# A change to a kernel

A Trainium2 kernel in Tile. Each change is traced through the code before it is run; then its result is given, and at the end why.

## The inputs

From the reference program:

~~~python
D_MODEL = 1024
BATCH = 1
SEQ = 512
DEPTH = 1
N_META = 16
A_HEADS = 4
A_DK = 64
A_DV = 2 * A_DK
B_HEADS = 4
B_DQ = 128
B_DC = 256
B_DV = 128
IDX_HEADS = 8
IDX_DIM = 64
IDX_TOPK_MAX = 256
REL_BUCKETS = 32
REL_MAX_DIST = 128
N_BIAS_HEADS = A_HEADS + B_HEADS
D_FF = 2816
Q_BLOCK = 128
EPS = 1e-6
A_SCALE = A_DK ** -0.5
B_SCALE = B_DC ** -0.5
IN_SIZES = (
    A_HEADS * 2 * A_DK,
    A_HEADS * 2 * A_DK,
    A_HEADS * A_DV,
    B_HEADS * B_DQ,
    B_DC,
    IDX_HEADS * IDX_DIM,
    IDX_DIM,
    IDX_HEADS,
)
N_IN = sum(IN_SIZES)
IN_SPLITS = [int(v) for v in np.cumsum(IN_SIZES)[:-1]]
D_MIX = A_HEADS * A_DV + B_HEADS * B_DV
kernel_name = 'hymba_diffattn_dsa_macaron'
_drawn_inputs = setup_inputs
def setup_inputs(seed: int = 0) -> dict:
    key = jax.random.key(seed)
    ks = jax.random.split(key, 32)
    f32 = jnp.float32
    def nrm(k, shape, scale):
        return jax.random.normal(k, shape, f32) * scale
    def gain(k, shape):
        return 1.0 + 0.02 * jax.random.normal(k, shape, f32)
    L = DEPTH
    return {
        'x': nrm(ks[0], (BATCH, SEQ, D_MODEL), 1.0),
        'meta_tokens': nrm(ks[1], (N_META, D_MODEL), 1.0),
        'rel_bias': nrm(ks[2], (REL_BUCKETS, N_BIAS_HEADS), 0.1),
        'ffn1_norm': gain(ks[3], (L, D_MODEL)),
        'ffn1_w_gate': nrm(ks[4], (L, D_MODEL, D_FF), D_MODEL ** -0.5),
        'ffn1_w_up': nrm(ks[5], (L, D_MODEL, D_FF), D_MODEL ** -0.5),
        'ffn1_w_down': nrm(ks[6], (L, D_FF, D_MODEL), D_FF ** -0.5),
        'mix_norm': gain(ks[7], (L, D_MODEL)),
        'w_in': nrm(ks[8], (L, D_MODEL, N_IN), D_MODEL ** -0.5),
        'a_q_norm': gain(ks[9], (L, A_DK)),
        'a_k_norm': gain(ks[10], (L, A_DK)),
        'a_lambda_q1': nrm(ks[11], (L, A_DK), 0.1),
        'a_lambda_k1': nrm(ks[12], (L, A_DK), 0.1),
        'a_lambda_q2': nrm(ks[13], (L, A_DK), 0.1),
        'a_lambda_k2': nrm(ks[14], (L, A_DK), 0.1),
        'a_subln': gain(ks[15], (L, A_DV)),
        'b_kv_norm': gain(ks[16], (L, B_DC)),
        'b_w_uk': nrm(ks[17], (L, B_HEADS, B_DQ, B_DC), B_DQ ** -0.5),
        'b_q_norm': gain(ks[18], (L, B_DC)),
        'b_w_uv': nrm(ks[19], (L, B_HEADS, B_DC, B_DV), B_DC ** -0.5),
        'w_out': nrm(ks[20], (L, D_MIX, D_MODEL), D_MIX ** -0.5),
        'ffn2_norm': gain(ks[21], (L, D_MODEL)),
        'ffn2_w_gate': nrm(ks[22], (L, D_MODEL, D_FF), D_MODEL ** -0.5),
        'ffn2_w_up': nrm(ks[23], (L, D_MODEL, D_FF), D_MODEL ** -0.5),
        'ffn2_w_down': nrm(ks[24], (L, D_FF, D_MODEL), D_FF ** -0.5),
    }
def setup_inputs(seed=0):
    import zlib
    import numpy as np
    out = dict(_drawn_inputs(seed))
    spreads = {}
    factors = {'ffn1_norm': 4.708,
     'mix_norm': 2.72,
     'a_q_norm': 5.233,
     'a_k_norm': 5.195,
     'a_lambda_k2': 3.114,
     'a_subln': 36.935,
     'b_kv_norm': 8.0,
     'b_q_norm': 8.0,
     'ffn2_norm': 22.063,
     'rel_bias': 5.934,
     'a_lambda_k1': 2.895}
    for name, (base, spread) in spreads.items():
        noise = np.random.default_rng([zlib.crc32(name.encode()), seed]).standard_normal(out[name].shape)
        drawn = base * np.exp(spread * noise) if base else spread * noise
        out[name] = __import__('jax').numpy.asarray(drawn.astype(out[name].dtype))
    for name, factor in factors.items():
        out[name] = (out[name] * factor).astype(out[name].dtype)
    return out
~~~

## The kernel

This version passes the check below. Parts that the changes do not touch are left out, as marked.

~~~python
import math
from contextlib import ExitStack
import numpy as np
import concourse.bass as bass
import concourse.tile as tile
from concourse import mybir
from concourse.act_sets import SETS
from concourse.masks import make_identity
from concourse._compat import with_exitstack
F32 = mybir.dt.float32
F32R = mybir.dt.float32r
AF = mybir.ActivationFunctionType
OP = mybir.AluOpType
AX = mybir.AxisListType
P = 128
D = 1024
KC = D // P
DFF = 2816
NF = DFF // P
SEQ = 512
META = 16
T = SEQ + META
NQ = SEQ // P
A_H = 4
DK = 64
B_H = 4
DC = 256
I_H = 8
I_D = 64
TOPK = min(256, SEQ // 4)
EPS = 1e-6
BIG = 1e30
BUCKETS = 32
MAX_DIST = 128
ETAB = T + P
LOG_EXP = [i for i, x in enumerate(SETS) if x.name == "natural_log_exp_and_others"][0]
LAM_INIT = 0.8 - 0.6 * math.exp(-0.3 * 0)
WSLOT = 4 * 264
MARK = lambda label: None
O_QA, O_KA, O_VA, O_QB, O_CKV, O_IQ, O_IK, O_IW = 0, 512, 1024, 1536, 2048, 2304, 2816, 2880
G_F1, G_MIX, G_F2, G_SUB, G_BQ, G_AQ, G_AK, G_N = 0, 8, 16, 24, 25, 27, 28, 29
def f32(ap):
    return ap.bitcast(F32)
def kts(t):
    return META + P * (t + 1)
class Weights:
    def __init__(self, nc, pool, blocks):
        self.nc, self.pool, self.blocks = nc, pool, blocks
        self.raw, self.parts = {}, {}
        self.low = nc.vector
        self.limit = len(blocks)
        self.nload = self.nconv = self.nget = 0
    def load(self):
        i = self.nload
        if i >= min(len(self.blocks), self.limit):
            return
        self.nload += 1
        b = self.blocks[i]
        t = self.pool.tile([P, WSLOT], F32, tag="raw", bufs=3, name=f"wr{i}")
        self.nc.sync.dma_start(t[:, : b.shape[1]], b)
        self.raw[i] = t
    def conv(self, low=None):
        i = self.nconv
        if i >= len(self.blocks):
            return
        while self.nload <= i:
            self.load()
        self.nconv += 1
        n = self.blocks[i].shape[1]
        r = self.raw.pop(i)
        hi = self.pool.tile([P, WSLOT], F32R, tag="whi", bufs=2, name=f"wh{i}")
        lo = self.pool.tile([P, WSLOT], F32R, tag="wlo", bufs=2, name=f"wl{i}")
        self.nc.scalar.activation(hi[:, :n], r[:, :n], AF.Copy)
        (low or self.low).tensor_sub(lo[:, :n], r[:, :n], f32(hi[:, :n]))
        self.parts[i] = (hi, lo)
        self.load()
    def get(self, ahead=True):
        i = self.nget
        self.nget += 1
        while self.nconv <= i:
            self.conv()
        if ahead:
            while self.nconv <= i + 1 and self.nconv < len(self.blocks):
                self.conv()
        return self.parts.pop(i)
@with_exitstack
def layer(ctx: ExitStack, tc: tile.TileContext, xT, gcols, kvg, lamv, rel, onehot,
          w1g, w1u, w1d, w2g, w2u, w2d, win_t, win_n, win_c, uk, uv, wo, out, dbg=None):
    nc = tc.nc
    PE, V, A, G = nc.tensor, nc.vector, nc.scalar, nc.gpsimd
    ctx.enter_context(tc.manual_schedule())
    pool = ctx.enter_context(tc.tile_pool(name="sb", bufs=1))
    wpool = ctx.enter_context(tc.tile_pool(name="wts", bufs=1))
    small = ctx.enter_context(tc.tile_pool(name="small", bufs=4))
    pp = ctx.enter_context(tc.tile_pool(name="ps", bufs=1, space=bass.MemoryType.PSUM))
    dram = ctx.enter_context(tc.tile_pool(name="dram", bufs=1, space=bass.MemoryType.DRAM))
    def pa(name):
        return pp.tile([P, 2, 512], F32, tag="pa", bufs=3, name=name)
    def pb(name):
        return pp.tile([P, 512], F32, tag="pb", bufs=2, name=name)
    def dump(name, ap):
        if dbg and name in dbg:
            nc.sync.dma_start(dbg[name], ap)
    h = pool.tile([P, KC, T], F32, name="h")
    hg = pool.tile([P, 2 * KC * T], F32R, name="hg")
    hgh = hg[:, : KC * T].rearrange("p (c t) -> p c t", c=KC)
    hgl = hg[:, KC * T:].rearrange("p (c t) -> p c t", c=KC)
    AR = pool.tile([P, 2 * NF * T + 32], F32R, name="AR")
    FA = pool.tile([P, 6624], F32, name="FA")
    R = pool.tile([P, T], F32, name="R")
    sqr = pool.tile([P, 2, T], F32R, name="sqr")
    Rn = pool.tile([P, 5], F32, name="Rn")
    score_off = [0, 144, 144 + 272, 144 + 272 + 400]
    scores = [FA[:, score_off[t]: score_off[t] + kts(t)] for t in range(NQ)]
    sqs, vv = FA[:, 0:T], FA[:, T: 2 * T]
    TT = [FA[:, 1344 + i * T: 1344 + (i + 1) * T] for i in range(2)]
    tmp = [FA[:, 2400 + i * T: 2400 + (i + 1) * T] for i in range(6)]
    TB = [FA[:, 5568 + i * T: 5568 + (i + 1) * T] for i in range(2)]
    blocks = []
# ... lines 120 to 128 left out
    blocks += [uk, uv]
    n_before_wo = len(blocks)
    blocks += [wo[m] for m in range(KC)]
    for wg, wu, wd in ((w2g, w2u, w2d),):
        for f in range(NF):
            blocks += [wg[f], wu[f]]
        for m in range(KC):
            blocks += [wd[m][:, 0:1024], wd[m][:, 1024:2048], wd[m][:, 2048:2816]]
    ws = Weights(nc, wpool, blocks)
    gc = pool.tile([P, G_N], F32, name="gc")
    nc.sync.dma_start(gc, gcols)
    ws.load()
    for m in range(KC):
        nc.scalar.dma_start(h[:, m, :], xT[:, m, :])
    ws.load()
    ident = pool.tile([P, P], F32, name="ident")
    make_identity(nc, ident)
    onesr = pool.tile([P, P], F32R, name="onesr")
    epst = pool.tile([P, 1], F32, name="epst")
    G.memset(epst, EPS)
    onef = TT[0]
    V.memset(onef[:, :P], 1.0)
    V.tensor_copy(onesr, onef[:, :P])
    def rsqrt_start(o, ss, n):
        A.activation(o, ss, AF.Ln, scale=1.0 / n, bias=epst)
        A.activation(o, o, AF.Exp, scale=-0.5)
    def rsqrt_refine(o, ss, n, w):
        V.scalar_tensor_tensor(w, ss, n * EPS, o, op0=OP.add, op1=OP.mult)
        V.scalar_tensor_tensor(w, w, -0.5 / n, o, op0=OP.mult, op1=OP.mult)
        V.scalar_tensor_tensor(o, w, 1.5, o, op0=OP.add, op1=OP.mult)
    def rsqrt_small(ss, n):
        shp = [P, ss.shape[1]]
        y = small.tile(shp, F32, tag=f"ry{shp[1]}", bufs=2, name="ry")
        w = small.tile(shp, F32, tag=f"rw{shp[1]}", bufs=2, name="rw")
        rsqrt_start(y, ss, n)
        rsqrt_refine(y, ss, n, w)
        return y
    def log_exp_tables():
        A.add_instruction(mybir.InstLoadActFuncSet(
            act_func_set_id=LOG_EXP, name=nc.get_next_instruction_name(),
            engine=mybir.EngineType.Activation, ins=[], outs=[]))
    def halves(ap, n):
        return ap.rearrange("p (a b) -> p a b", a=2) if n > 512 else ap
    def split_h(m, goff, c0):
        g = gc[:, goff + m: goff + m + 1]
        A.activation(hgh[:, m, c0:], h[:, m, c0:], AF.Copy, scale=g)
        V.scalar_tensor_tensor(hgl[:, m, c0:], h[:, m, c0:], g, f32(hgh[:, m, c0:]),
                               op0=OP.mult, op1=OP.subtract)
        if m == 0:
            A.activation(sqs[:, c0:], h[:, m, c0:], AF.Square)
        else:
            t = TT[m % 2]
            A.activation(t[:, c0:], h[:, m, c0:], AF.Square)
            G.tensor_add(sqs[:, c0:], sqs[:, c0:], t[:, c0:])
    def rms_total(goff, c0):
        A.activation(sqr[:, 0, c0:], sqs[:, c0:], AF.Copy)
        V.tensor_sub(sqr[:, 1, c0:], sqs[:, c0:], f32(sqr[:, 0, c0:]))
        n = T - c0
        ps = pa("rms")
        if goff != G_F1:
            log_exp_tables()
        if n > 512:
            for i in range(2):
                for k in range(2):
                    PE.matmul(ps[:, i, : T // 2], onesr, sqr[:, k, i * (T // 2): (i + 1) * (T // 2)],
                              start=(k == 0), stop=(k == 1))
            src = ps[:, :, : T // 2]
        else:
            for k in range(2):
                PE.matmul(ps[:, 0, :n], onesr, sqr[:, k, c0:], start=(k == 0), stop=(k == 1))
            src = ps[:, 0, :n]
        Rv = halves(R[:, c0:], n)
        rsqrt_start(Rv, src, D)
        rsqrt_refine(Rv, src, D, halves(TT[0][:, c0:], n))
    kvgt = pool.tile([P, DC], F32, name="kvgt")
    lam = pool.tile([P, 1], F32, name="lam")
    gk = pool.tile([P, 1], F32, name="gk")
    gb = pool.tile([P, 2], F32, name="gb")
    gs = pool.tile([P, 1], F32, name="gs")
    dtab = dram.tile([I_H + 1, ETAB], F32, name="dtab")
    drep = dram.tile([I_H + 1, P, ETAB], F32, name="drep")
    oh = FA[:, 5568: 5568 + ETAB]
    rb = small.tile([BUCKETS + 1, I_H + 1], F32, tag="rb", bufs=1, name="rb")
# ... lines 212 to 216 left out
    G.dma_start(kvgt, bass.AP(tensor=kvg.tensor, offset=kvg.offset, ap=[[0, P], [1, DC]]))
    G.dma_start(lt, bass.AP(tensor=lamv.tensor, offset=lamv.offset, ap=[[0, P], [DK, 4], [1, DK]]))
    def mixer_constants():
        lsum = small.tile([P, 2], F32, tag="lsum", bufs=1, name="lsum")
        V.tensor_mul(lt[:, 0:2, :], lt[:, 0:2, :], lt[:, 2:4, :])
        V.reduce_sum(lsum, lt[:, 0:2, :], axis=AX.X)
        lexp = small.tile([P, 2], F32, tag="lexp", bufs=1, name="lexp")
# ... lines 224 to 229 left out
    def bias_table():
# ... lines 231 to 238 left out
        G.dma_start(drep, bass.AP(tensor=dtab.tensor, offset=dtab.offset,
                                  ap=[[ETAB, I_H + 1], [0, P], [1, ETAB]]))
    def load_bias(dst, hd):
        G.dma_start(dst, bass.AP(tensor=drep.tensor, offset=drep.offset + hd * P * ETAB + P - 1,
                                 ap=[[ETAB - 1, P], [1, T]]))
    def bias_win(tt, t):
        return tt[:, P * (NQ - 1 - t): T]
    log_exp_tables()
# ... lines 247 to 250 left out
    def ffn(goff_next, c0, after_first, post_extra):
        n = T - c0
        gh, gl = AR[:, : NF * T], AR[:, NF * T: 2 * NF * T]
        gh = gh.rearrange("p (c t) -> p c t", c=NF)
        gl = gl.rearrange("p (c t) -> p c t", c=NF)
        cols = [(0, T // 2), (T // 2, T)] if n > 512 else [(c0, T)]
        def pv(ps):
            return ps[:, :, : T // 2] if n > 512 else ps[:, 0, :n]
        def mm(ps, wh, wl, nk, xh, xl, k0, ktot):
            wh = wh[:, : nk * P].rearrange("p (k m) -> p k m", k=nk)
            wl = wl[:, : nk * P].rearrange("p (k m) -> p k m", k=nk)
            for k in range(nk):
                kk = k0 + k
                for p_, (w, x) in enumerate(((wh, xh), (wh, xl), (wl, xh))):
                    for i, (a, b) in enumerate(cols):
                        PE.matmul(ps[:, i, : b - a], w[:, k, :], x[:, kk, a:b],
                                  start=(kk == 0 and p_ == 0), stop=(kk == ktot - 1 and p_ == 2))
        for f in range(NF):
            pg = pa(f"g{f}")
            mm(pg, *ws.get(), KC, hgh, hgl, 0, KC)
            if f == 0:
                after_first()
            if f == 3 and goff_next is not None:
                bias_table()
            pu = pa(f"u{f}")
            mm(pu, *ws.get(), KC, hgh, hgl, 0, KC)
            b3 = (f % 2) * 3
            t, s, u = (halves(tmp[b3 + i][:, :n], n) for i in range(3))
            Rv = halves(R[:, c0:], n)
            V.tensor_mul(t, pv(pg), Rv)
            A.activation(s, t, AF.Silu)
            V.tensor_mul(u, pv(pu), Rv)
            V.tensor_mul(u, s, u)
            uf = tmp[b3 + 2][:, :n]
            A.activation(gh[:, f, c0:], uf, AF.Copy)
            V.tensor_sub(gl[:, f, c0:], uf, f32(gh[:, f, c0:]))
        MARK("down")
        for m in range(KC):
            pd = pa(f"d{m}")
            for k0, nk in ((0, 8), (8, 8), (16, 6)):
                mm(pd, *ws.get(), nk, gh, gl, k0, NF)
            hm = halves(h[:, m, c0:], n)
            V.scalar_tensor_tensor(hm, pv(pd), 0.5, hm, op0=OP.mult, op1=OP.add)
            post_extra(m)
    hsave = dram.tile([P, KC, SEQ], F32, name="hsave")
    def post1(m):
        split_h(m, G_MIX, 0)
        nc.sync.dma_start(hsave[:, m, :], h[:, m, META:])
    MARK("ffn1")
    ffn(G_MIX, 0, lambda: rms_total(G_F1, 0), post1)
    for m in range(KC):
        dump(f"h1_{m}", h[:, m, :])
    qb = [AR[:, i * 1024: (i + 1) * 1024] for i in range(4)]
    qbh, qbl = [q[:, :512] for q in qb], [q[:, 512:] for q in qb]
    iqh, iql = qbh, qbl
    SL = 4096
    slot = [AR[:, SL + i * 2080: SL + (i + 1) * 2080] for i in range(4)]
    kh, kl = [s[:, 0:T] for s in slot], [s[:, T: 2 * T] for s in slot]
    qh, ql = [s[:, 1056: 1568] for s in slot], [s[:, 1568: 2080] for s in slot]
    ikh, ikl = slot[3][:, 0:T], slot[3][:, T: 2 * T]
    qlh = [s[:, 0:1024].rearrange("p (c t) -> p c t", c=2) for s in slot]
    qll = [s[:, 1024:2048].rearrange("p (c t) -> p c t", c=2) for s in slot]
    VA = SL + 4 * 2080
    vah = AR[:, VA: VA + 2560].rearrange("p (j d) -> p j d", j=5)
    val = AR[:, VA + 2560: VA + 5120].rearrange("p (j d) -> p j d", j=5)
    CN = VA + 5120
    cnh = AR[:, CN: CN + 1280].rearrange("p (j d) -> p j d", j=5)
    cnl = AR[:, CN + 1280: CN + 2560].rearrange("p (j d) -> p j d", j=5)
    cth = AR[:, CN + 2560: CN + 3616].rearrange("p (c t) -> p c t", c=2)
    ctl = AR[:, CN + 3616: CN + 4672].rearrange("p (c t) -> p c t", c=2)
    oh_, ol_ = [None] * 8, [None] * 8
    for i in range(4):
        oh_[i], ol_[i] = qbh[i], qbl[i]
        oh_[4 + i], ol_[4 + i] = slot[i][:, 0:512], slot[i][:, 512:1024]
    aTh = [hg[:, i * 4096: i * 4096 + 2048].rearrange("p (c t) -> p c t", c=4) for i in range(2)]
    aTl = [hg[:, i * 4096 + 2048: i * 4096 + 4096].rearrange("p (c t) -> p c t", c=4) for i in range(2)]
    def tok(j):
        return (0, P) if j == 0 else (META + P * (j - 1), META + P * j)
    pe_q, dve_q = [], []
    credit = [0.0]
    def fill(npe, us):
        for _ in range(npe):
            if pe_q:
                pe_q.pop(0)()
        credit[0] = min(credit[0] + us, 4.0) if dve_q else 0.0
        while dve_q and credit[0] > 0:
            cost, f = dve_q.pop(0)
            credit[0] -= cost
            f()
    def proj_t(ps, full):
        wh, wl = ws.get()
        wh = wh[:, :1024].rearrange("p (k m) -> p k m", k=KC)
        wl = wl[:, :1024].rearrange("p (k m) -> p k m", k=KC)
        cols = [(0, T // 2), (T // 2, T)] if full else [(META, T)]
        for k in range(KC):
            for p_, (w, x) in enumerate(((wh, hgh), (wh, hgl), (wl, hgh))):
                for i, (a, b) in enumerate(cols):
                    o = ps[:, i, : b - a] if full else ps[:, : b - a]
                    PE.matmul(o, w[:, k, :], x[:, k, a:b], start=(k == 0 and p_ == 0),
                              stop=(k == KC - 1 and p_ == 2))
    def split_ps(hi, lo, src):
        A.activation(hi, src, AF.Copy)
        V.tensor_sub(lo, src, f32(hi))
    MARK("iq/ik")
    ws.low = G
    ws.limit = n_before_wo
# ... lines 357 to 377 left out
    wq = pool.tile([P, NQ, I_H], F32, name="wq")
    cau = TT[1]
    load_bias(cau, I_H)
    load_bias(TT[0], 0)
    def natural(tiles, n, evac, nfill, mid=None):
        wn = [None, None]
        pts = {}
        for s in range(2):
            wh, wl = ws.get()
            wh = wh[:, : 4 * n].rearrange("p (k m) -> p k m", k=4)
            wl = wl[:, : 4 * n].rearrange("p (k m) -> p k m", k=4)
            if s == 1 and mid is not None:
                mid()
            for x, j in enumerate(tiles):
                if s == 0 and x % 2 == 0:
                    pts[x // 2] = pa("nat")
                ps = pts[x // 2][:, x % 2, :n]
                a, b = tok(j)
                for k in range(4):
                    kk = s * 4 + k
                    for p_, (w, xx) in enumerate(((wh, hgh), (wh, hgl), (wl, hgh))):
                        PE.matmul(ps, xx[:, kk, a:b], w[:, k, :], start=(kk == 0 and p_ == 0),
                                  stop=(kk == KC - 1 and p_ == 2))
                if s == 1:
                    evac(x, j, ps)
                fill(*nfill)
    def dots_unit(t, hd):
        c, b = hd // 2, 64 * (hd % 2)
        K = kts(t)
# ... lines 407 to 424 left out
    def topk_round(t):
        m8 = small.tile([P, 8], F32, tag="m8", name="m8")
        V.max(m8, scores[t])
        V.match_replace(scores[t], m8, scores[t], -3e38)
    def topk_mask(t):
        V.tensor_scalar(scores[t], scores[t], -2e38, BIG, op0=OP.is_gt, op1=OP.mult)
    css = small.tile([P, 5], F32, tag="css", bufs=1, name="css")
    craw = FA[:, 2400 + 2 * T: 2400 + 2 * T + 5 * DC].rearrange("p (j d) -> p j d", j=5)
    def ckv_evac(x, j, ps):
        rn = Rn[:, j: j + 1]
        if j > 0:
            V.tensor_scalar(wq[:, j - 1, :], ps[:, DC: DC + I_H], rn, rn, op0=OP.mult, op1=OP.mult)
            V.tensor_scalar_mul(wq[:, j - 1, :], wq[:, j - 1, :], I_H ** -0.5)
        A.activation(craw[:, j, :], ps[:, :DC], AF.Copy, scale=rn)
        sq = tmp[5][:, 0:DC]
        A.activation(sq, craw[:, j, :], AF.Square, accum_out=css[:, j: j + 1])
# ... lines 441 to 443 left out
        for hd in range(I_H):
            pe_q.append(lambda t=t, hd=hd: dots_unit(t, hd))
    def ckv_norm():
        rc = rsqrt_small(css, DC)
        for j in range(5):
            V.scalar_tensor_tensor(craw[:, j, :], craw[:, j, :], rc[:, j: j + 1], kvgt,
                                   op0=OP.mult, op1=OP.mult)
        A.activation(cnh, craw, AF.Copy)
        V.tensor_sub(cnl, craw, f32(cnh))
    def ckv_finish():
        for c in range(2):
            transposes(lambda j, nr: craw[:nr, j, c * P: (c + 1) * P], cth[:, c, :], ctl[:, c, :], None)
    def transposes(src, dh, dl, gain, tiles=(0, 1, 2, 3, 4)):
# ... lines 457 to 473 left out
    kss = small.tile([P, 20], F32, tag="kss", bufs=1, name="kss")
    def head_evac(x, j, ps):
        rn = Rn[:, j: j + 1]
        A.activation(kraw[:, x, :], ps, AF.Copy, scale=rn)
        sq = tmp[5][:, 0:DC]
        A.activation(sq, ps, AF.Square, scale=rn)
        V.reduce_sum(kss[:, 4 * x: 4 * x + 4], sq.rearrange("p (g d) -> p g d", g=4), axis=AX.X)
    def heads_norm(nt):
        rk = rsqrt_small(kss[:, : 4 * nt], DK)
        kv_ = kraw[:, :nt, :].rearrange("p j (g d) -> p (j g) d", g=4)
        V.tensor_mul(kv_, kv_, rk[:, :, None].to_broadcast([P, 4 * nt, DK]))
    def heads_finish(g, nt, dh, dl, gain):
        off = 0 if nt == 5 else 1
        for i in range(2):
            hd = 2 * g + i
            transposes(lambda j, nr: kraw[:nr, j - off, i * P: (i + 1) * P], dh[hd], dl[hd], gain,
                       (0, 1, 2, 3, 4) if nt == 5 else (1, 2, 3, 4))
    def va_evac(g):
        def f(x, j, ps):
            rn = Rn[:, j: j + 1]
            o = vah[:, j, g * DC: (g + 1) * DC]
            A.activation(o, ps, AF.Copy, scale=rn)
            V.scalar_tensor_tensor(val[:, j, g * DC: (g + 1) * DC], ps, rn, f32(o),
                                   op0=OP.mult, op1=OP.subtract)
# ... lines 498 to 503 left out
    MARK("ka")
    natural(all5, DC, head_evac, (1, 0.9))
    heads_norm(5)
    natural(all5, DC, head_evac, (1, 0.9), lambda: heads_finish(0, 5, kh, kl, gk))
    while pe_q:
        fill(1, 0)
    heads_norm(5)
    MARK("qa")
    natural(q4, DC, head_evac, (1, 0.9), lambda: heads_finish(1, 5, kh, kl, gk))
    heads_norm(4)
    natural(q4, DC, head_evac, (1, 0.9), lambda: heads_finish(0, 4, qh, ql, None))
    heads_norm(4)
    MARK("qb")
    for c in range(4):
        ps = pb(f"qb{c}")
        proj_t(ps, False)
        if c == 0:
            heads_finish(1, 4, qh, ql, None)
        split_ps(qbh[c], qbl[c], ps)
        fill(0, 4.0)
    MARK("att")
    ukh, ukl = ws.get(ahead=False)
    uvh, uvl = ws.get(ahead=False)
    ukh, ukl = (w[:, :1024].rearrange("p (h c) -> p h c", h=B_H) for w in (ukh, ukl))
    uvh, uvl = (w[:, :1024].rearrange("p (h c d) -> p h c d", h=B_H, c=2) for w in (uvh, uvl))
    xr = [wpool.tile([P, WSLOT], F32R, tag="raw", bufs=3, name=f"xr{i}") for i in range(3)]
    olh, oll = (x[:, :1024].rearrange("p (c t) -> p c t", c=2) for x in xr[1:])
    MB = CN + 4672
    aM = [(xr[0][:META, 0:512], xr[0][:META, 512:1024]), (AR[:META, MB: MB + 512], AR[:META, MB + 512: MB + 1024])]
    aMh, aMl = [m[0] for m in aM], [m[1] for m in aM]
    units = []
    for hd in ((0, 0), (0, 1), (1, 0), (0, 2), (1, 1), (0, 3), (1, 2), (1, 3)):
        units += [(hd[0], hd[1], t) for t in range(NQ)]
    st = {}
    sbuf = tmp + [h[:, 5, :], h[:, 6, :]]
    def u_scores(i):
        kind, hd, t = units[i]
        K = kts(t)
        if t == 1 and i + 3 < len(units):
            load_bias(TT[(i // 4 + 1) % 2], units[i + 3][1] + A_H * units[i + 3][0])
        bt = bias_win(TT[(i // 4) % 2], t)
        if kind == 1:
            tb = TB[i % 2][:, :K]
            G.tensor_add(tb, bt, scores[t])
            bt = tb
        big = K > 512
        parts = [(0, K // 2), (K // 2, K)] if big else [(0, K)]
        sm = []
        nm = 2 if kind == 0 else 1
        ps = None
        for m in range(nm):
            if ps is None or big:
                ps = pa(f"s{i}")
            for x, (a, b) in enumerate(parts):
                o = ps[:, x if big else m, : b - a]
                if kind == 0:
                    r0 = 64 * m
                    for p_, (l, r) in enumerate(((qh, kh), (qh, kl), (ql, kh))):
                        PE.matmul(o, l[hd][r0: r0 + 64, t * P: (t + 1) * P], r[hd][r0: r0 + 64, a:b],
                                  start=(p_ == 0), stop=(p_ == 2))
                else:
                    for c in range(2):
                        for p_, (l, r) in enumerate(((qlh, cth), (qlh, ctl), (qll, cth))):
                            PE.matmul(o, l[hd][:, c, t * P: (t + 1) * P], r[:, c, a:b],
                                      start=(c == 0 and p_ == 0), stop=(c == 1 and p_ == 2))
            sv = ps[:, :, : K // 2] if big else ps[:, m, :K]
            s = sbuf[(i % 4) * 2 + m][:, :K]
            mn = small.tile([P, 1], F32, tag=f"mn{m}", name="mn")
            V.tensor_tensor_reduce(out=halves(s, K), in0=sv, in1=halves(bt, K), scale=1.0, scalar=3e38,
                                   op0=OP.add, op1=OP.min, accum_out=mn)
            sm.append((s, mn))
        sums = small.tile([P, 2], F32, tag="sums", name="sums")
        for m, (s, mn) in enumerate(sm):
            A.activation(s, s, AF.Exp, scale=-1.0, bias=mn, accum_out=sums[:, m: m + 1])
        st[i] = (sm, sums)
    def u_norm(i):
        kind, hd, t = units[i]
        sm, sums = st[i]
        nm = len(sm)
        rs = small.tile([P, 2], F32, tag="rs", name="rs")
        V.reciprocal(rs[:, :nm], sums[:, :nm])
        s0 = sm[0][0]
        if kind == 0:
            s1 = sm[1][0]
            c1 = small.tile([P, 1], F32, tag="c1", name="c1")
            V.tensor_mul(c1, rs[:, 1:2], lam)
            G.tensor_scalar_mul(s1, s1, c1)
            V.scalar_tensor_tensor(s0, s0, rs[:, 0:1], s1, op0=OP.mult, op1=OP.subtract)
        else:
            V.tensor_scalar_mul(s0, s0, rs[:, 0:1])
    def u_trans(i):
        kind, hd, t = units[i]
        b = (i // 4) % 2
        s0 = st[i][0][0][0]
        pt = pa(f"t{i}")
        PE.transpose(pt[:META, 1, :P], s0[:, :META], ident)
        for c in range(t + 1):
            PE.transpose(pt[:, 0, c * P: (c + 1) * P], s0[:, META + c * P: META + (c + 1) * P], ident)
        tc_ = slice(t * P, (t + 1) * P)
        A.activation(aMh[b][:, tc_], pt[:META, 1, :P], AF.Copy)
        pc = pt[:, 0, : (t + 1) * P].rearrange("p (c q) -> p c q", c=t + 1)
        A.activation(aTh[b][:, : t + 1, tc_], pc, AF.Copy)
        st[i] = (pt, pc)
    def u_low(i):
        t, b = units[i][2], (i // 4) % 2
        pt, pc = st.pop(i)
        tc_ = slice(t * P, (t + 1) * P)
        V.tensor_sub(aMl[b][:, tc_], pt[:META, 1, :P], f32(aMh[b][:, tc_]))
        V.tensor_sub(aTl[b][:, : t + 1, tc_], pc, f32(aTh[b][:, : t + 1, tc_]))
    def values(o, vh, vl, d0, b):
        seq = []
        for p_ in range(3):
            v, a = ((vh, aMh[b]), (vh, aMl[b]), (vl, aMh[b]))[p_]
            seq.append((o, v[:META, 0, d0: d0 + P], a))
        for c in range(NQ):
            for p_ in range(3):
                v, a = ((vh, aTh[b]), (vh, aTl[b]), (vl, aTh[b]))[p_]
                seq.append((o[:, c * P:], v[:, c + 1, d0: d0 + P], a[:, c, c * P:]))
        for x, (oo, l, r) in enumerate(seq):
            PE.matmul(oo, l, r, start=(x == 0), stop=(x == len(seq) - 1))
    vv_a, vv_b, vv_c = (h[:, i, :SEQ] for i in range(3))
    qlraw = h[:, 3:5, :].rearrange("p a t -> p (a t)")[:, :1024].rearrange("p (t c) -> p t c", t=NQ)
    def head_a(hd, b):
        o = pb("oa")
        values(o, vah, val, hd * P, b)
        A.activation(vv_a, o, AF.Square)
        A.activation(sqr[:, 0, :SEQ], vv_a, AF.Copy)
        G.tensor_sub(sqr[:, 1, :SEQ], vv_a, f32(sqr[:, 0, :SEQ]))
        def mean():
            ms = pb("ms")
            for k in range(2):
                PE.matmul(ms, onesr, sqr[:, k, :SEQ], start=(k == 0), stop=(k == 1))
            rsqrt_start(vv_b, ms, P)
            def finish():
                rsqrt_refine(vv_b, ms, P, vv_c)
                V.scalar_tensor_tensor(vv_b, o, gs, vv_b, op0=OP.mult, op1=OP.mult)
                split_ps(oh_[hd], ol_[hd], vv_b)
                if hd == A_H - 1:
                    reload_h((0, 1, 2, 3, 4, 7))
            return finish
        return mean
    def head_b(hd, b):
        def half(c):
            ol = pb("ol")
            values(ol, cnh, cnl, c * P, b)
            split_ps(olh[:, c, :], oll[:, c, :], ol)
            return (lambda: half(1)) if c == 0 else rest
        def rest():
            o = pb("ob")
            for c in range(2):
                for p_, (l, r) in enumerate(((uvh, olh), (uvh, oll), (uvl, olh))):
                    PE.matmul(o, l[:, hd, c, :], r[:, c, :], start=(c == 0 and p_ == 0),
                              stop=(c == 1 and p_ == 2))
            split_ps(oh_[4 + hd], ol_[4 + hd], o)
        return half(0)
    def reload_h(ms):
        for m in ms:
            nc.sync.dma_start(h[:, m, META:], hsave[:, m, :])
    def q_latent(hd):
        ss = small.tile([P, NQ], F32, tag="qss", name="qss")
        for t in range(NQ):
            if t % 2 == 0:
                pq = pa("ql")
            o = pq[:, t % 2, :DC]
            for p_, (l, r) in enumerate(((qbh, ukh), (qbh, ukl), (qbl, ukh))):
                PE.matmul(o, l[hd][:, t * P: (t + 1) * P], r[:, hd, :], start=(p_ == 0), stop=(p_ == 2))
            A.activation(qlraw[:, t, :], o, AF.Copy, scale=Rn[:, t + 1: t + 2])
            A.activation(vv_c[:, :DC], qlraw[:, t, :], AF.Square, accum_out=ss[:, t: t + 1])
        def norm():
            rq = rsqrt_small(ss, DC)
            for t in range(NQ):
                G.tensor_scalar_mul(qlraw[:, t, :], qlraw[:, t, :], rq[:, t: t + 1])
            def finish():
                pt = pa("qt")
                for c in range(2):
                    for t in range(NQ):
                        PE.transpose(pt[:, c, t * P: (t + 1) * P], qlraw[:, t, c * P: (c + 1) * P], ident)
                for c in range(2):
                    g = gb[:, c: c + 1]
                    A.activation(qlh[hd][:, c, :], pt[:, c, :], AF.Copy, scale=g)
                    V.scalar_tensor_tensor(qll[hd][:, c, :], pt[:, c, :], g, f32(qlh[hd][:, c, :]),
                                           op0=OP.mult, op1=OP.subtract)
            return finish
        return norm
    n = len(units)
    pending = []
    for i in range(n + 8):
        now, pending = pending, []
        tr = 0 <= i - 3 < n
        if tr:
            u_trans(i - 3)
        if 0 <= i - 2 < n:
            u_norm(i - 2)
        if i < n:
            u_scores(i)
        if tr:
            u_low(i - 3)
        pending = [r for r in [f() for f in now] if r is not None]
        if tr and units[i - 3][2] == NQ - 1:
            kind, hd, t = units[i - 3]
            pending.append(lambda f=(head_a, head_b)[kind], hd=hd, b=((i - 3) // 4) % 2: f(hd, b))
        if i < n and units[i][0] == 0 and units[i][2] == NQ - 1:
            pending.append(q_latent(units[i][1]))
        if i == n - 1:
            ws.limit = len(blocks)
            ws.conv()
        if i < 8:
            fill(0, 4.0)
    assert not pending
    reload_h((5, 6))
    MARK("wo")
    for m in range(KC):
        ps = pb(f"wo{m}")
        wh, wl = ws.get()
        wh = wh[:, :1024].rearrange("p (k m) -> p k m", k=KC)
        wl = wl[:, :1024].rearrange("p (k m) -> p k m", k=KC)
        for k in range(KC):
            for p_, (w, x) in enumerate(((wh, oh_), (wh, ol_), (wl, oh_))):
                PE.matmul(ps, w[:, k, :], x[k], start=(k == 0 and p_ == 0), stop=(k == KC - 1 and p_ == 2))
        V.tensor_add(h[:, m, META:], ps, h[:, m, META:])
        dump(f"h2_{m}", h[:, m, META:])
        split_h(m, G_F2, META)
    def store(m):
        nc.sync.dma_start(out[m], h[:, m, META:])
    MARK("ffn2")
    ws.low = V
    ffn(None, META, lambda: rms_total(G_F2, META), store)
def _bucket_onehot():
    e = np.arange(ETAB)
# ... lines 733 to 740 left out
def _lhs_blocks(w):
    k, n = w.shape
    return np.ascontiguousarray(w.reshape(k // P, P, n // P, P).transpose(2, 1, 0, 3).reshape(n // P, P, k))
def _rhs_halves(w):
    n = w.shape[1]
    return w.reshape(2, 4, P, n).transpose(0, 2, 1, 3).reshape(2, P, 4 * n)
def arrays_of(inputs):
# ... lines 748 to 751 left out
    cols = [a["ffn1_norm"][0].reshape(KC, P).T, a["mix_norm"][0].reshape(KC, P).T,
            a["ffn2_norm"][0].reshape(KC, P).T, a["a_subln"][0][:, None],
            a["b_q_norm"][0].reshape(2, P).T, np.tile(a["a_q_norm"][0], 2)[:, None],
            np.tile(a["a_k_norm"][0], 2)[:, None]]
# ... lines 756 to 776 left out
_INS = ["xT", "gcols", "kvg", "lamv", "rel", "onehot", "w1g", "w1u", "w1d", "w2g", "w2u", "w2d",
        "win_t", "win_n", "win_c", "uk", "uv", "wo"]
def kernel(**inputs):
# ... lines 780 to 783 left out
    args = [nc.dram_tensor(n, arrays[n].shape, mybir.dt.from_np(arrays[n].dtype), kind="ExternalInput").ap()
            for n in _INS]
    out = nc.dram_tensor("out_0_dram", (KC, P, SEQ), F32, kind="ExternalOutput").ap()
# ... lines 787 to 792 left out
~~~

## The check

Each version is built for the chip and then run in the instruction-level simulator with its race detector on. The run must end, and the outputs must be finite and agree with the reference within bounds. A version can fail by a data race, a semaphore race, a deadlock, NaN or inf, wrong values, a read of memory that it has not written, or a refusal by the build. The simulator fills memory that was never written with NaN and refuses most reads of bytes that still belong to an earlier tile. Tile gives a tile its slot at its first write; tiles of one tag take their slots in the order in which the code first writes them, while other ready work may be reordered; a deadlock over slots is found when the kernel is built.

## Change 1, to the kernel above

~~~diff
--- before.py
+++ after.py
@@ -101,7 +101,8 @@
     def dump(name, ap):
         if dbg and name in dbg:
             nc.sync.dma_start(dbg[name], ap)
-    h = pool.tile([P, KC, T], F32, name="h")
+    h0 = pool.tile([P, KC, T], F32, tag="h", name="h0")
+    res = [h0]
     hg = pool.tile([P, 2 * KC * T], F32R, name="hg")
     hgh = hg[:, : KC * T].rearrange("p (c t) -> p c t", c=KC)
     hgl = hg[:, KC * T:].rearrange("p (c t) -> p c t", c=KC)
@@ -139,7 +140,7 @@
     nc.sync.dma_start(gc, gcols)
     ws.load()
     for m in range(KC):
-        nc.scalar.dma_start(h[:, m, :], xT[:, m, :])
+        nc.scalar.dma_start(h0[:, m, :], xT[:, m, :])
     ws.load()
     ident = pool.tile([P, P], F32, name="ident")
     make_identity(nc, ident)
@@ -170,7 +171,7 @@
     def halves(ap, n):
         return ap.rearrange("p (a b) -> p a b", a=2) if n > 512 else ap
     def split_h(m, goff, c0):
-        g = gc[:, goff + m: goff + m + 1]
+        g, h = gc[:, goff + m: goff + m + 1], res[0]
         A.activation(hgh[:, m, c0:], h[:, m, c0:], AF.Copy, scale=g)
         V.scalar_tensor_tensor(hgl[:, m, c0:], h[:, m, c0:], g, f32(hgh[:, m, c0:]),
                                op0=OP.mult, op1=OP.subtract)
@@ -289,17 +290,17 @@
             pd = pa(f"d{m}")
             for k0, nk in ((0, 8), (8, 8), (16, 6)):
                 mm(pd, *ws.get(), nk, gh, gl, k0, NF)
-            hm = halves(h[:, m, c0:], n)
+            hm = halves(res[0][:, m, c0:], n)
             V.scalar_tensor_tensor(hm, pv(pd), 0.5, hm, op0=OP.mult, op1=OP.add)
             post_extra(m)
     hsave = dram.tile([P, KC, SEQ], F32, name="hsave")
     def post1(m):
         split_h(m, G_MIX, 0)
-        nc.sync.dma_start(hsave[:, m, :], h[:, m, META:])
+        nc.sync.dma_start(hsave[:, m, :], h0[:, m, META:])
     MARK("ffn1")
     ffn(G_MIX, 0, lambda: rms_total(G_F1, 0), post1)
     for m in range(KC):
-        dump(f"h1_{m}", h[:, m, :])
+        dump(f"h1_{m}", h0[:, m, :])
     qb = [AR[:, i * 1024: (i + 1) * 1024] for i in range(4)]
     qbh, qbl = [q[:, :512] for q in qb], [q[:, 512:] for q in qb]
     iqh, iql = qbh, qbl
@@ -322,8 +323,6 @@
     for i in range(4):
         oh_[i], ol_[i] = qbh[i], qbl[i]
         oh_[4 + i], ol_[4 + i] = slot[i][:, 0:512], slot[i][:, 512:1024]
-    aTh = [hg[:, i * 4096: i * 4096 + 2048].rearrange("p (c t) -> p c t", c=4) for i in range(2)]
-    aTl = [hg[:, i * 4096 + 2048: i * 4096 + 4096].rearrange("p (c t) -> p c t", c=4) for i in range(2)]
     def tok(j):
         return (0, P) if j == 0 else (META + P * (j - 1), META + P * j)
     pe_q, dve_q = [], []
@@ -514,44 +513,43 @@
     natural(q4, DC, head_evac, (1, 0.9), lambda: heads_finish(0, 4, qh, ql, None))
     heads_norm(4)
     MARK("qb")
-    for c in range(4):
+    def q_b(c):
         ps = pb(f"qb{c}")
         proj_t(ps, False)
-        if c == 0:
-            heads_finish(1, 4, qh, ql, None)
         split_ps(qbh[c], qbl[c], ps)
-        fill(0, 4.0)
+    q_b(0)
+    heads_finish(1, 4, qh, ql, None)
     MARK("att")
-    ukh, ukl = ws.get(ahead=False)
-    uvh, uvl = ws.get(ahead=False)
-    ukh, ukl = (w[:, :1024].rearrange("p (h c) -> p h c", h=B_H) for w in (ukh, ukl))
-    uvh, uvl = (w[:, :1024].rearrange("p (h c d) -> p h c d", h=B_H, c=2) for w in (uvh, uvl))
-    xr = [wpool.tile([P, WSLOT], F32R, tag="raw", bufs=3, name=f"xr{i}") for i in range(3)]
-    olh, oll = (x[:, :1024].rearrange("p (c t) -> p c t", c=2) for x in xr[1:])
+    h2 = pool.tile([P, KC * T], F32R, tag="h", name="h2")
+    aTh, aTl = [[x[:, i * 2048: (i + 1) * 2048].rearrange("p (c t) -> p c t", c=4) for x in (h2, hg)]
+                for i in range(2)]
     MB = CN + 4672
-    aM = [(xr[0][:META, 0:512], xr[0][:META, 512:1024]), (AR[:META, MB: MB + 512], AR[:META, MB + 512: MB + 1024])]
-    aMh, aMl = [m[0] for m in aM], [m[1] for m in aM]
+    aMh = [AR[:META, MB: MB + 512], hg[:META, 4096:4608]]
+    aMl = [AR[:META, MB + 512: MB + 1024], hg[:META, 4608:5120]]
+    olh, oll = (hg[:, 5120 + i * 1024: 6144 + i * 1024].rearrange("p (c t) -> p c t", c=2) for i in range(2))
+    chain = pa("chain")
+    uku, uvu, buf = [], [], {}
     units = []
-    for hd in ((0, 0), (0, 1), (1, 0), (0, 2), (1, 1), (0, 3), (1, 2), (1, 3)):
-        units += [(hd[0], hd[1], t) for t in range(NQ)]
+    for kind, hd in ((0, 0), (0, 1), (0, 2), (1, 0), (0, 3), (1, 1), (1, 2), (1, 3)):
+        units += [(kind, hd, t) for t in range(NQ)]
+    n = len(units)
     st = {}
-    sbuf = tmp + [h[:, 5, :], h[:, 6, :]]
+    def bias_of(i):
+        return bias_win(TT[(i // 4) % 2], units[i][2])
+    def u_mask(i):
+        kind, hd, t = units[i]
+        if kind == 1:
+            G.tensor_add(TB[i % 2][:, : kts(t)], bias_of(i), scores[t])
     def u_scores(i):
         kind, hd, t = units[i]
         K = kts(t)
-        if t == 1 and i + 3 < len(units):
-            load_bias(TT[(i // 4 + 1) % 2], units[i + 3][1] + A_H * units[i + 3][0])
-        bt = bias_win(TT[(i // 4) % 2], t)
-        if kind == 1:
-            tb = TB[i % 2][:, :K]
-            G.tensor_add(tb, bt, scores[t])
-            bt = tb
+        if t == 2 and i + 2 < n:
+            load_bias(TT[(i // 4 + 1) % 2], units[i + 2][1] + A_H * units[i + 2][0])
         big = K > 512
         parts = [(0, K // 2), (K // 2, K)] if big else [(0, K)]
-        sm = []
-        nm = 2 if kind == 0 else 1
+        views = []
         ps = None
-        for m in range(nm):
+        for m in range(2 if kind == 0 else 1):
             if ps is None or big:
                 ps = pa(f"s{i}")
             for x, (a, b) in enumerate(parts):
@@ -566,8 +564,15 @@
                         for p_, (l, r) in enumerate(((qlh, cth), (qlh, ctl), (qll, cth))):
                             PE.matmul(o, l[hd][:, c, t * P: (t + 1) * P], r[:, c, a:b],
                                       start=(c == 0 and p_ == 0), stop=(c == 1 and p_ == 2))
-            sv = ps[:, :, : K // 2] if big else ps[:, m, :K]
-            s = sbuf[(i % 4) * 2 + m][:, :K]
+            views.append(ps[:, :, : K // 2] if big else ps[:, m, :K])
+        st[i] = views
+    def u_soft(i):
+        kind, hd, t = units[i]
+        K = kts(t)
+        bt = bias_of(i) if kind == 0 else TB[i % 2][:, :K]
+        sm = []
+        for m, sv in enumerate(st[i]):
+            s = tmp[(i % 3) * 2 + m][:, :K]
             mn = small.tile([P, 1], F32, tag=f"mn{m}", name="mn")
             V.tensor_tensor_reduce(out=halves(s, K), in0=sv, in1=halves(bt, K), scale=1.0, scalar=3e38,
                                    op0=OP.add, op1=OP.min, accum_out=mn)
@@ -577,7 +582,7 @@
             A.activation(s, s, AF.Exp, scale=-1.0, bias=mn, accum_out=sums[:, m: m + 1])
         st[i] = (sm, sums)
     def u_norm(i):
-        kind, hd, t = units[i]
+        kind = units[i][0]
         sm, sums = st[i]
         nm = len(sm)
         rs = small.tile([P, 2], F32, tag="rs", name="rs")
@@ -585,132 +590,168 @@
         s0 = sm[0][0]
         if kind == 0:
             s1 = sm[1][0]
-            c1 = small.tile([P, 1], F32, tag="c1", name="c1")
-            V.tensor_mul(c1, rs[:, 1:2], lam)
-            G.tensor_scalar_mul(s1, s1, c1)
+            V.tensor_scalar(s1, s1, rs[:, 1:2], lam, op0=OP.mult, op1=OP.mult)
             V.scalar_tensor_tensor(s0, s0, rs[:, 0:1], s1, op0=OP.mult, op1=OP.subtract)
         else:
             V.tensor_scalar_mul(s0, s0, rs[:, 0:1])
     def u_trans(i):
-        kind, hd, t = units[i]
-        b = (i // 4) % 2
+        t, b = units[i][2], (i // 4) % 2
         s0 = st[i][0][0][0]
-        pt = pa(f"t{i}")
-        PE.transpose(pt[:META, 1, :P], s0[:, :META], ident)
+        pt = pb(f"t{i}")
         for c in range(t + 1):
-            PE.transpose(pt[:, 0, c * P: (c + 1) * P], s0[:, META + c * P: META + (c + 1) * P], ident)
-        tc_ = slice(t * P, (t + 1) * P)
-        A.activation(aMh[b][:, tc_], pt[:META, 1, :P], AF.Copy)
-        pc = pt[:, 0, : (t + 1) * P].rearrange("p (c q) -> p c q", c=t + 1)
-        A.activation(aTh[b][:, : t + 1, tc_], pc, AF.Copy)
-        st[i] = (pt, pc)
+            PE.transpose(pt[:, c * P: (c + 1) * P], s0[:, META + c * P: META + (c + 1) * P], ident)
+        pm = pt[:META, (t + 1) * P: (t + 2) * P] if t < NQ - 1 else pb(f"tm{i}")[:META, :P]
+        PE.transpose(pm, s0[:, :META], ident)
+        pc = pt[:, : (t + 1) * P].rearrange("p (c q) -> p c q", c=t + 1)
+        st[i] = (pc, pm)
+    def u_high(i):
+        t, b = units[i][2], (i // 4) % 2
+        pc, pm = st[i]
+        q = slice(t * P, (t + 1) * P)
+        A.activation(aTh[b][:, : t + 1, q], pc, AF.Copy)
+        A.activation(aMh[b][:, q], pm, AF.Copy)
     def u_low(i):
         t, b = units[i][2], (i // 4) % 2
-        pt, pc = st.pop(i)
-        tc_ = slice(t * P, (t + 1) * P)
-        V.tensor_sub(aMl[b][:, tc_], pt[:META, 1, :P], f32(aMh[b][:, tc_]))
-        V.tensor_sub(aTl[b][:, : t + 1, tc_], pc, f32(aTh[b][:, : t + 1, tc_]))
+        pc, pm = st.pop(i)
+        q = slice(t * P, (t + 1) * P)
+        V.tensor_sub(aTl[b][:, : t + 1, q], pc, f32(aTh[b][:, : t + 1, q]))
+        V.tensor_sub(aMl[b][:, q], pm, f32(aMh[b][:, q]))
     def values(o, vh, vl, d0, b):
         seq = []
-        for p_ in range(3):
-            v, a = ((vh, aMh[b]), (vh, aMl[b]), (vl, aMh[b]))[p_]
+        for v, a in ((vh, aMh[b]), (vh, aMl[b]), (vl, aMh[b])):
             seq.append((o, v[:META, 0, d0: d0 + P], a))
         for c in range(NQ):
-            for p_ in range(3):
-                v, a = ((vh, aTh[b]), (vh, aTl[b]), (vl, aTh[b]))[p_]
+            for v, a in ((vh, aTh[b]), (vh, aTl[b]), (vl, aTh[b])):
                 seq.append((o[:, c * P:], v[:, c + 1, d0: d0 + P], a[:, c, c * P:]))
         for x, (oo, l, r) in enumerate(seq):
             PE.matmul(oo, l, r, start=(x == 0), stop=(x == len(seq) - 1))
-    vv_a, vv_b, vv_c = (h[:, i, :SEQ] for i in range(3))
-    qlraw = h[:, 3:5, :].rearrange("p a t -> p (a t)")[:, :1024].rearrange("p (t c) -> p t c", t=NQ)
     def head_a(hd, b):
-        o = pb("oa")
+        o, ms = chain[:, 0, :], chain[:, 1, :]
+        sq, y = buf["vv"][:, :SEQ], R[:, :SEQ]
         values(o, vah, val, hd * P, b)
-        A.activation(vv_a, o, AF.Square)
-        A.activation(sqr[:, 0, :SEQ], vv_a, AF.Copy)
-        G.tensor_sub(sqr[:, 1, :SEQ], vv_a, f32(sqr[:, 0, :SEQ]))
-        def mean():
-            ms = pb("ms")
-            for k in range(2):
-                PE.matmul(ms, onesr, sqr[:, k, :SEQ], start=(k == 0), stop=(k == 1))
-            rsqrt_start(vv_b, ms, P)
-            def finish():
-                rsqrt_refine(vv_b, ms, P, vv_c)
-                V.scalar_tensor_tensor(vv_b, o, gs, vv_b, op0=OP.mult, op1=OP.mult)
-                split_ps(oh_[hd], ol_[hd], vv_b)
-                if hd == A_H - 1:
-                    reload_h((0, 1, 2, 3, 4, 7))
-            return finish
-        return mean
+        yield
+        A.activation(sq, o, AF.Square)
+        A.activation(sqr[:, 0, :SEQ], sq, AF.Copy)
+        G.tensor_sub(sqr[:, 1, :SEQ], sq, f32(sqr[:, 0, :SEQ]))
+        yield
+        for k in range(2):
+            PE.matmul(ms, onesr, sqr[:, k, :SEQ], start=(k == 0), stop=(k == 1))
+        yield
+        rsqrt_start(y, ms, P)
+        yield
+        yield
+        rsqrt_refine(y, ms, P, sq)
+        V.scalar_tensor_tensor(y, o, gs, y, op0=OP.mult, op1=OP.mult)
+        yield
+        yield
+        A.activation(oh_[hd], y, AF.Copy)
+        yield
+        yield
+        V.tensor_sub(ol_[hd], y, f32(oh_[hd]))
+        yield
     def head_b(hd, b):
-        def half(c):
-            ol = pb("ol")
+        for c in range(2):
+            ol = chain[:, c, :]
             values(ol, cnh, cnl, c * P, b)
-            split_ps(olh[:, c, :], oll[:, c, :], ol)
-            return (lambda: half(1)) if c == 0 else rest
-        def rest():
-            o = pb("ob")
-            for c in range(2):
-                for p_, (l, r) in enumerate(((uvh, olh), (uvh, oll), (uvl, olh))):
-                    PE.matmul(o, l[:, hd, c, :], r[:, c, :], start=(c == 0 and p_ == 0),
-                              stop=(c == 1 and p_ == 2))
-            split_ps(oh_[4 + hd], ol_[4 + hd], o)
-        return half(0)
-    def reload_h(ms):
-        for m in ms:
-            nc.sync.dma_start(h[:, m, META:], hsave[:, m, :])
+            yield
+            if c == 1:
+                V.tensor_sub(oll[:, 0, :], chain[:, 0, :], f32(olh[:, 0, :]))
+            A.activation(olh[:, c, :], ol, AF.Copy)
+            yield
+        yield
+        V.tensor_sub(oll[:, 1, :], chain[:, 1, :], f32(olh[:, 1, :]))
+        yield
+        o = chain[:, 0, :]
+        uvh, uvl = uvu
+        for c in range(2):
+            for p_, (l, r) in enumerate(((uvh, olh), (uvh, oll), (uvl, olh))):
+                PE.matmul(o, l[:, hd, c, :], r[:, c, :], start=(c == 0 and p_ == 0),
+                          stop=(c == 1 and p_ == 2))
+        yield
+        A.activation(oh_[4 + hd], o, AF.Copy)
+        V.tensor_sub(ol_[4 + hd], o, f32(oh_[4 + hd]))
+        yield
     def q_latent(hd):
+        ukh, ukl = uku
+        qlraw = buf["ql"][:, :1024].rearrange("p (t c) -> p t c", t=NQ)
         ss = small.tile([P, NQ], F32, tag="qss", name="qss")
+        pq = pa("ql").rearrange("p a (b c) -> p (a b) c", b=2)
         for t in range(NQ):
-            if t % 2 == 0:
-                pq = pa("ql")
-            o = pq[:, t % 2, :DC]
             for p_, (l, r) in enumerate(((qbh, ukh), (qbh, ukl), (qbl, ukh))):
-                PE.matmul(o, l[hd][:, t * P: (t + 1) * P], r[:, hd, :], start=(p_ == 0), stop=(p_ == 2))
-            A.activation(qlraw[:, t, :], o, AF.Copy, scale=Rn[:, t + 1: t + 2])
-            A.activation(vv_c[:, :DC], qlraw[:, t, :], AF.Square, accum_out=ss[:, t: t + 1])
-        def norm():
-            rq = rsqrt_small(ss, DC)
+                PE.matmul(pq[:, t, :], l[hd][:, t * P: (t + 1) * P], r[:, hd, :],
+                          start=(p_ == 0), stop=(p_ == 2))
+        for t in range(NQ):
+            A.activation(qlraw[:, t, :], pq[:, t, :], AF.Copy, scale=Rn[:, t + 1: t + 2])
+        yield
+        for t in range(NQ):
+            A.activation(buf["sq"][:, :DC], qlraw[:, t, :], AF.Square, accum_out=ss[:, t: t + 1])
+        y = small.tile([P, NQ], F32, tag="rqy", bufs=2, name="rqy")
+        w = small.tile([P, NQ], F32, tag="rqw", bufs=2, name="rqw")
+        rsqrt_start(y, ss, DC)
+        yield
+        rsqrt_refine(y, ss, DC, w)
+        for t in range(NQ):
+            V.tensor_scalar_mul(qlraw[:, t, :], qlraw[:, t, :], y[:, t: t + 1])
+        yield
+        for c in range(2):
+            pt = pa("qt")
             for t in range(NQ):
-                G.tensor_scalar_mul(qlraw[:, t, :], qlraw[:, t, :], rq[:, t: t + 1])
-            def finish():
-                pt = pa("qt")
-                for c in range(2):
-                    for t in range(NQ):
-                        PE.transpose(pt[:, c, t * P: (t + 1) * P], qlraw[:, t, c * P: (c + 1) * P], ident)
-                for c in range(2):
-                    g = gb[:, c: c + 1]
-                    A.activation(qlh[hd][:, c, :], pt[:, c, :], AF.Copy, scale=g)
-                    V.scalar_tensor_tensor(qll[hd][:, c, :], pt[:, c, :], g, f32(qlh[hd][:, c, :]),
-                                           op0=OP.mult, op1=OP.subtract)
-            return finish
-        return norm
-    n = len(units)
-    pending = []
-    for i in range(n + 8):
-        now, pending = pending, []
-        tr = 0 <= i - 3 < n
+                PE.transpose(pt[:, 0, t * P: (t + 1) * P], qlraw[:, t, c * P: (c + 1) * P], ident)
+            g = gb[:, c: c + 1]
+            A.activation(qlh[hd][:, c, :], pt[:, 0, :], AF.Copy, scale=g)
+            V.scalar_tensor_tensor(qll[hd][:, c, :], pt[:, 0, :], g, f32(qlh[hd][:, c, :]),
+                                   op0=OP.mult, op1=OP.subtract)
+            if c == 0:
+                yield
+    chains, qchains = [], []
+    def advance(gs_):
+        for g in list(gs_):
+            if next(g, 1) == 1:
+                gs_.remove(g)
+    i = 0
+    u_scores(0)
+    while i < n or chains or st:
+        tr = 0 <= i - 2 < n
+        if 0 <= i - 1 < n:
+            u_norm(i - 1)
+        advance(chains)
         if tr:
-            u_trans(i - 3)
-        if 0 <= i - 2 < n:
-            u_norm(i - 2)
+            u_trans(i - 2)
         if i < n:
-            u_scores(i)
+            u_soft(i)
+        advance(qchains)
         if tr:
-            u_low(i - 3)
-        pending = [r for r in [f() for f in now] if r is not None]
-        if tr and units[i - 3][2] == NQ - 1:
-            kind, hd, t = units[i - 3]
-            pending.append(lambda f=(head_a, head_b)[kind], hd=hd, b=((i - 3) // 4) % 2: f(hd, b))
+            u_high(i - 2)
+        advance(chains)
+        if tr:
+            u_low(i - 2)
+        if i + 1 < n:
+            u_mask(i + 1)
+            u_scores(i + 1)
+        if tr and units[i - 2][2] == NQ - 1:
+            kind, hd, t = units[i - 2]
+            chains.append((head_a, head_b)[kind](hd, ((i - 2) // 4) % 2))
         if i < n and units[i][0] == 0 and units[i][2] == NQ - 1:
-            pending.append(q_latent(units[i][1]))
+            if i == NQ - 1:
+                for x, w in ((uku, ws.get(ahead=False)), (uvu, ws.get(ahead=False))):
+                    x += list(w)
+                uku[:] = [w[:, :1024].rearrange("p (h c) -> p h c", h=B_H) for w in uku]
+                uvu[:] = [w[:, :1024].rearrange("p (h c d) -> p h c d", h=B_H, c=2) for w in uvu]
+                for x in ("ql", "vv", "sq"):
+                    buf[x] = wpool.tile([P, WSLOT], F32, tag="raw", bufs=3, name=f"buf_{x}")
+            qchains.append(q_latent(units[i][1]))
+        if i < B_H - 1:
+            q_b(i + 1)
         if i == n - 1:
             ws.limit = len(blocks)
             ws.conv()
         if i < 8:
             fill(0, 4.0)
-    assert not pending
-    reload_h((5, 6))
+        i += 1
+    h3 = pool.tile([P, KC, T], F32, tag="h", name="h3")
+    res[0] = h3
+    for m in range(KC):
+        nc.sync.dma_start(h3[:, m, META:], hsave[:, m, :])
     MARK("wo")
     for m in range(KC):
         ps = pb(f"wo{m}")
@@ -720,11 +761,10 @@
         for k in range(KC):
             for p_, (w, x) in enumerate(((wh, oh_), (wh, ol_), (wl, oh_))):
                 PE.matmul(ps, w[:, k, :], x[k], start=(k == 0 and p_ == 0), stop=(k == KC - 1 and p_ == 2))
-        V.tensor_add(h[:, m, META:], ps, h[:, m, META:])
-        dump(f"h2_{m}", h[:, m, META:])
+        V.tensor_add(h3[:, m, META:], ps, h3[:, m, META:])
         split_h(m, G_F2, META)
     def store(m):
-        nc.sync.dma_start(out[m], h[:, m, META:])
+        nc.sync.dma_start(out[m], h3[:, m, META:])
     MARK("ffn2")
     ws.low = V
     ffn(None, META, lambda: rms_total(G_F2, META), store)
~~~

### Trace

**Step 1. The hunks in order.**
- `h` becomes `h0` under tag `"h"`, with a holder `res`. The input loads, `split_h`, the down projection and `post1` follow it.
- The old `aTh`/`aTl` views of `hg` go.
- The `qb` loop becomes `q_b(c)`. `q_b(0)` runs before attention and 1 to 3 inside the loop. Four `fill(0, 4.0)` calls go.
- `h2` (tag `"h"`) carries buffer 0 of `aTh`/`aTl`. `hg` carries buffer 1, `aMh[1]`/`aMl[1]` and `olh`/`oll`.
- `chain = pa("chain")` is one long-lived PSUM tile. The unit order changes.
- `u_scores` splits into `u_mask`, `u_scores` and `u_soft`. `sbuf` shrinks to `tmp`, three deep.
- `u_trans` moves to tag `pb`, and `u_high` is new.
- `head_a`, `head_b` and `q_latent` become generators. `R` and three `raw` tiles are their scratch.
- `h3` (tag `"h"`) is reloaded from `hsave` for `wo` and the second FFN.

**Step 2. Tag `"h"`: does any generation outlive its slot?** `pool` has `bufs=1`. `h0` has [8, 528] and `h2` 4224 four-byte elements, so the slot size is the same. The last printed accesses of `h0` are the `hsave` stores, `split_h` and the dumps, all in ffn1. `h2` is first written in `u_high(0)` at i=2. `h3` is first written by the reload, after the last `values` on buffer 0. Each release lies earlier in the code than the next first write. `h3[:, m, :META]` stays unwritten, but `split_h(m, G_F2, META)`, `ffn(None, META, ...)` and `store` all begin at META. Whether an omitted line names `h` cannot be seen.

**Step 3. `hg` reuse against `q_b`.** `proj_t` reads all of `hgh`/`hgl`; the last call, `q_b(3)`, is at i=2. The first buffer-1 write is `u_high(4)` at i=6, and `olh` is written later still. Ranges: 0:2048, 2048:4096, 4096:4608, 4608:5120, 5120:6144 and 6144:7168, within 2·8·528=8448. For buffer 0, MB = 17536+4672 = 22208, and 22208+1024 = 23232 fits AR's 23264. No overlap appears.

**Step 4. PSUM tag `pa`, three slots with one held by `chain`.** Could the code need a fourth? A kind-0 unit with t=3 has K=528, so it takes two tiles. Iteration i ends with `u_scores(i + 1)`; these tiles die in `u_soft(i + 1)`. The first `advance(chains)` comes before that: two score tiles plus `chain` make three. `advance(qchains)` follows `u_soft(i)`, and `ql` and `qt` are each evacuated in the step that writes them. At i=8 the old `q_latent` finishes `qt` and the next starts `ql`: at most three again. `chain` takes its slot only at the first `values`, i=6. Every wait is on earlier code, so no cycle forms.

**Step 5. Tag `pb`, two slots.** `u_trans(3)` takes `t3` and `tm3`; both die in `u_low(3)` of the same iteration. Between them no other `pb` tile is taken. `q_b(1..3)` comes after `u_low`. At t=2 the meta transpose occupies 384:512, inside the bank. Each transpose is a single group, so the clearing of written-bits, which the Trainium skill's PSUM page describes for a whole bank, destroys no partial sum.

**Step 6. Do chains overlap on `chain`, `R` and scratch?** A chain is appended every four iterations and advanced twice per iteration, so eight segments run before a successor starts. `head_a`: 1 values, 2 square, 3 mean, 4 rsqrt start, 6 refine, 8 high copy, 10 low. Its successor's segment 1 overwrites `chain[:, 0, :]` in the pass of old segment 9, after segment 6 read `o`. A successor `head_a` writes `sq` in the pass of old segment 10; the last read of `sq` was in 6. It writes `y` three passes after old segment 9, when old segment 10 has read `y`. `head_b` finishes its work in segment 8, so nothing spills. Its segment 4 reads bank 0 for `oll[:, 0, :]` before segment 7 rewrites bank 0. The sharing holds.

**Step 7. `R` as `y`.** `R` held the row statistics, but the later projections use `Rn`, and `rms_total(G_F2, META)` rewrites `R[:, META:]` before ffn2 reads it.

**Step 8. Weight slots.** `q_b(3)` converts `uk` ahead. At i=3 the two `get(ahead=False)` calls yield `uk` and then convert `uv` into the slot freed by block qb3. With `ws.limit = n_before_wo` no further raw tile is loaded, so the three `raw` slots are free for `buf`. First writes: `ql` and `sq` at i=4 and 5, `vv` at i=6 or 7, each before a read. Last uses: `q_latent(3)` around i=24, `head_a(3)` around i=25. `ws.conv()` at i=31 comes after both, and after the last `ukh` read at i=20.

**Step 9. Latent queries and output aliases.** `qchains` gets head 0 at i=3, and its matmuls at i=4 follow `q_b(3)`. `qlh[hd]` overwrites `kh`/`kl`, and `qll[hd]` overwrites `qh`/`ql`, of a head whose scores are already issued. Head 3 starts at i=20 and ends at i=24; `u_scores(28)` is issued at i=27. `oh_[hd]` overwrites `qbh[hd]` about five iterations after `q_latent` read it. `oh_[4 + hd]` replaces `qlh[hd]` after that group's scores.

**Step 10. Bias and score buffers.** At t=2, `units[i + 2]` is t=0 of the next group, and TT index `(i // 4 + 1) % 2` matches `bias_of`. That TT half was last read in the previous group's `u_soft` or `u_mask`, already issued. TB parity gives each mask two trips. `tmp[(i % 3) * 2 + m]` is rewritten at i+3, after `u_trans(i)` at i+2.

**Step 11. Is the top-k queue still drained?** Eight `fill(0, 4.0)` calls remain where twelve stood, and nothing asserts that `dve_q` is empty. A leftover round or mask would give finite wrong values. The rounds' costs sit in omitted lines. Before it, `ka` and `qa` make 36 fills of 0.9 µs each, about 32 µs, and 32 µs of credit follow. Sixteen rounds per block fit that if a round costs around 1 µs. The first use of masked scores also moved, from unit 8 to `u_mask(12)` at i=11. This stays a possible fault, not a shown one.

**Step 12. Operands and banks.** `V.tensor_scalar(s1, s1, rs[:, 1:2], lam, ...)` has two [P, 1] fp32 scalars, the shared dtype that the Trainium skill's Vector page asks for. `G` touches only SBUF. Each new V instruction has at most one PSUM input. In `u_high`/`u_low`, ScalarE may read `pm` while VectorE reads `pc` in one bank for t<3; the PSUM page counts such a pair as a collision. Both views belong to one tile, and Tile's tracker serializes any same-bank pair of two engines within a tensor. `chain` uses its two banks through the same tracking.

**Step 13. Space and loop end.** `rqy`/`rqw` replace the four-wide `ry`/`rw`, and `c1` disappears, so SBUF does not grow. The loop ends once `st` and `chains` empty; `next(g, 1)` returns None on a yield and 1 at the end.

**Step 14. Forecast.** No fault is certain. The leading risk is wrong values from an undrained `dve_q` (step 11). The riskiest new access is the shared `chain` tile, closed by two `advance(chains)` calls per iteration against one new chain per four. A pass is the likelier result.

Verdict before the run: it passes the check (chance of passing: 73 in 100).

### Result

The version passed the check.

## Why change 1 passed

A near version deadlocked:

~~~text
DeadlockException: Deadlock detected!
Tile qt_6148 (needed by I-6149, InstMatmult from kernel.py::699) is waiting for a slot of tag 'pa' of pool 'ps' (bufs=3); all of that tag's slots are held by chain_5742, s7_6130, s7_6137.
Tile wr93_7167 (needed by I-7168, InstDMACopy from kernel.py::60) is waiting for a slot of tag 'raw' of pool 'wts' (bufs=3); all of that tag's slots are held by buf_ql_6001, buf_sq_6003, buf_vv_6002.
If the tiles on a line above must be live at the same time, raise bufs= for their tag or give some of them another tag.
  line 827, in kernel: with tile.TileContext(nc) as tc:
~~~

From that version to this one:

~~~diff
--- before.py
+++ after.py
@@ -715,5 +715,4 @@
         if 0 <= i - 1 < n:
             u_norm(i - 1)
-        advance(qchains)
         advance(chains)
         if tr:
@@ -721,4 +720,5 @@
         if i < n:
             u_soft(i)
+        advance(qchains)
         if tr:
             u_high(i - 2)
~~~

The tightest place is tag `pa`, with `bufs=3`. `chain` holds one slot from the first `values`, at i=6. `u_scores(7)`, issued at the end of i=6, is a kind-0 unit with K=528, so `if ps is None or big` takes two tiles. At i=7 all three slots are held, and `q_latent(0)`, appended at i=3 and started at i=4, reaches its fourth segment: `pt = pa("qt")`.

In the passing version `u_soft(i)` precedes `advance(qchains)`. The reductions in `u_soft(7)` are the last reads of the two score tiles, so `qt` waits only for earlier code.

The near version advanced `qchains` before `u_soft(i)`. Its message names exactly this state: `qt_6148` waits while `chain_5742`, `s7_6130` and `s7_6137` hold the slots. The reads that would free `s7`, the reductions of `u_soft(7)`, come later in the code, likely behind `qt`'s own evacuation on the vector queue. `chain` is needed further on too.

The second line, `wr93` waiting on the three `buf_` tiles, is likely a consequence: their last reads lie beyond the stuck point. The passing version has the same `raw` sharing, and there those reads complete.

The deciding rule comes from the message and the check's text: a slot is taken at first write, and a cycle over slots stops the build.

On a chip. No chip run of this version is shown, and a pass in the simulator leaves that open.

The trace in hindsight. Step 4 decided it: it counted two score tiles plus `chain` and noted that `advance(qchains)` follows `u_soft(i)`, the very order the near version lacks. It did not name i=7, where the full count first meets `qt`; i=11 repeats it.

Step 8 is loose in two figures. "vv at i=6 or 7": the second `advance(chains)` at i=6 writes it, so i=6. "head_a(3) around i=25": the chain starts at i=22 and last uses `vv` in segment 6, at i=24. Its conclusion stands.

Step 14 ranked `chain` sharing as the riskiest access; the near run points to the `pa` slot count instead.

Step 11 rested on left-out costs; the pass settles that these inputs give values within the check's bounds, not how much margin the draining of the queue has. Steps 2 and 8 also leaned on left-out lines.

To carry over. When a long-lived tile takes one slot of a PSUM tag, count the slots held at each later first write, and check that the reads freeing a slot stand earlier in the code than the write needing it, especially when generator steps move past a consumer.
